# A change to a kernel

A Trainium2 kernel in raw Bass. Each change is traced through the code before it is run; then its result is given, and at the end why.

## The inputs

From the reference program:

~~~python
D_MODEL = 1024
BATCH = 1
SEQ = 256
DEPTH = 2
N_META = 16
EPS = 1e-6
SSD_D_INNER = 2 * D_MODEL
SSD_HEAD_DIM = 64
SSD_HEADS = SSD_D_INNER // SSD_HEAD_DIM
SSD_GROUPS = 8
SSD_HPG = SSD_HEADS // SSD_GROUPS
SSD_STATE = 128
SSD_CONV = 4
SSD_CHUNK = 128
SSD_CONV_DIM = SSD_D_INNER + 2 * SSD_GROUPS * SSD_STATE
SSD_IN_DIM = SSD_D_INNER + SSD_CONV_DIM + SSD_HEADS
MLA_HEADS = 16
MLA_NOPE = 64
MLA_ROPE = 32
MLA_V = 64
MLA_QK = MLA_NOPE + MLA_ROPE
MLA_Q_RANK = 384
MLA_KV_RANK = 256
MLA_IN_DIM = MLA_Q_RANK + MLA_KV_RANK + MLA_ROPE
ROPE_THETA = 10000.0
ATTN_BLOCK = 128
D_FF = 4 * D_MODEL
N_SSD_LAYERS = (DEPTH + 1) // 2
N_MLA_LAYERS = DEPTH // 2
N_MEM = 256
RMS_EPS = 1e-6
N_SUBNORMS = 6
ML_HEADS = 4
ML_QK_DIM = D_MODEL // 2 // ML_HEADS
ML_V_DIM = D_MODEL // ML_HEADS
ML_CHUNK = 64
ML_GATE_CAP = 15.0
ML_IN_WIDTH = 2 * ML_HEADS * ML_QK_DIM + 2 * D_MODEL + 2 * ML_HEADS
SB_HEADS = 16
SB_HEAD_DIM = D_MODEL // SB_HEADS
SB_BLOCK = 128
XA_HEADS = 4
def setup_inputs(seed=0):
    out = dict(first_inputs(seed))
    for name, value in second_inputs(seed + 1).items():
        if name != "x":
            out[name + "_2"] = value
    return out
def setup_inputs(seed=0):
    import zlib
    import numpy as np
    out = dict(_drawn_inputs(seed))
    spreads = {}
    factors = {'ssd_norm': 2.672,
     'mla_q_a_norm': 8.0,
     'mla_kv_a_norm': 8.0,
     'mla_q_norm': 8.0,
     'mla_k_norm': 8.0,
     'mem_norm_gain_2': 28.159,
     'ml_head_gain_2': 51.136,
     'norm_gains_2': 4.818}
    for name, (base, spread) in spreads.items():
        noise = np.random.default_rng([zlib.crc32(name.encode()), seed]).standard_normal(out[name].shape)
        drawn = base * np.exp(spread * noise) if base else spread * noise
        out[name] = __import__('jax').numpy.asarray(drawn.astype(out[name].dtype))
    for name, factor in factors.items():
        out[name] = (out[name] * factor).astype(out[name].dtype)
    return out
~~~

## The kernel

This version passes the check below. Parts that the changes do not touch are left out, as marked.

~~~python
from contextlib import ExitStack
import concourse.bass as bass
from concourse import mybir
ALU = mybir.AluOpType
ACT = mybir.ActivationFunctionType
AX = mybir.AxisListType
F32 = mybir.dt.float32
F32R = mybir.dt.float32r
T1 = 272
T2 = 256
NMETA = 16
TILES = [(0, 16), (16, 128), (144, 128)]
# ... lines 13 to 27 stand in the diff
    "mlain": (1, 6, 8), "wqb": (1, 16, 3), "wk": (1, 8, 2), "wv": (1, 8, 2), "mlao": (1, 8, 8),
    "gate": (1, 1, 8), "mlin": (1, 24, 8), "mlo": (1, 8, 8), "sbqkv": (1, 24, 8), "sbo": (1, 8, 8),
    "xq0": (1, 8, 8), "xkv0": (1, 16, 8), "xo0": (1, 8, 8), "xq1": (1, 8, 8), "xkv1": (1, 16, 8), "xo1": (1, 8, 8),
    "gu0": (1, 44, 8), "gu1": (1, 44, 8),
# ... lines 32 to 37 left out
class Program:
    def __init__(self, sem):
        self.sem = sem
        self.queues = {e: [] for e in ("pe", "act", "dve", "pool", "sp")}
        self.seen = {e: {} for e in self.queues}
        self.stage("init")
    def stage(self, name):
        self.cur = {e: [self.sem(f"{e}_{name}"), 0] for e in ("pe", "act", "dve", "pool")}
    def do(self, e, fn, waits, inc=True):
        q = self.queues[e]
        seen = self.seen[e]
        for w in flat(waits):
            s, n = w
            if seen.get(s.name, 0) < n:
                seen[s.name] = n
                q.append(waiting(s, n))
        if not inc:
            q.append(fn)
            return None
        c = self.cur[e]
        c[1] += 1
        q.append(counting(fn, c[0]))
        return (c[0], c[1])
def waiting(s, n):
    return lambda eng: eng.wait_ge(s, n)
# ... lines 63 to 75 left out
        self.free = []
        self.tok = None
# ... lines 78 to 81 left out
    def next(self):
        s = self.slots[self.n % len(self.slots)]
        self.n += 1
        return s
def build_program(nc, cpack, xin, memin, W, out, plan, record):
    with ExitStack() as ctx:
# ... lines 88 to 90 left out
        def sem(name):
            return ctx.enter_context(nc.semaphore(tag + name))
        P = Program(sem)
        cp = sb("cp", [128, NCOL])
        def cc(name, i=0, w=None, p0=0, p1=128):
            a, full = COLS[name]
            return cp[p0:p1, a + i:a + i + (full - i if w is None else w)]
        X = sb("X", [128, 8, T1])
        HNH = sb("HNH", [128, 8, T1], F32R)
        HNL = sb("HNL", [128, 8, T1], F32R)
        ASH = sb("ASH", [128, 16, T1], F32R)
# ... lines 102 to 119 left out
        def mm(o, l, r, start, stop, waits=(), inc=True, skip=False):
            return P.do("pe", lambda e: e.matmul(o, l, r, start=start, stop=stop, skip_group_check=skip), waits, inc)
        def tp(o, i, waits=(), inc=True):
            n = i.shape[0]
            idn = cc("ident", 0, n, 0, n)
            return P.do("pe", lambda e: e.transpose(o, i, idn), waits, inc)
        def act(o, i, f, waits=(), scale=1.0, bias=0.0, accum=None):
            if f == ACT.Tanh:
                tables("exp_and_others")
            if accum is None:
                return P.do("act", lambda e: e.activation(o, i, f, bias=bias, scale=scale), waits)
            return P.do("act", lambda e: e.activation(o, i, f, bias=bias, scale=scale, accum_out=accum), waits)
        def tt(eng, o, a, b, op, waits=()):
            return P.do(eng, lambda e: e.tensor_tensor(o, a, b, op), waits)
        def ts(eng, o, a, s1, op0, s2=None, op1=None, waits=()):
            if op1 is None:
                return P.do(eng, lambda e: e.tensor_scalar(o, a, s1, None, op0), waits)
            return P.do(eng, lambda e: e.tensor_scalar(o, a, s1, s2, op0, op1), waits)
        def stt(eng, o, a, s, b, op0, op1, waits=()):
            return P.do(eng, lambda e: e.scalar_tensor_tensor(out=o, in0=a, scalar=s, in1=b, op0=op0, op1=op1), waits)
        def copy(eng, o, a, waits=()):
            if eng == "act":
                return act(o, a, ACT.Copy, waits)
            return P.do(eng, lambda e: e.tensor_copy(o, a), waits)
        def recip(o, a, waits=()):
            return P.do("dve", lambda e: e.reciprocal(o, a), waits)
        def red(o, a, op, negate, waits=()):
            return P.do("dve", lambda e: e.tensor_reduce(o, a, AX.X, op, negate=negate), waits)
        def mset(eng, o, v, waits=()):
            return P.do(eng, lambda e: e.memset(o, v), waits)
        def bc(ap, n):
            return ap.unsqueeze(1).broadcast_to([ap.shape[0], n, ap.shape[1]])
# ... lines 152 to 165 stand in the diff
                aset[0] = name
                P.queues["act"].append(lambda e: e.preload_act_table_set(name))
        LOGS = "natural_log_exp_and_others"
# ... lines 169 to 172 left out
        def load(i):
# ... lines 174 to 176 left out
            dma(RAW[:, i % NRAW, 0:kc * 128], W[name][r, m], s_raw[i % NRAW], w)
        def high_part(i):
# ... lines 179 to 181 left out
            t = act(wh, raw, ACT.Copy, [(s_raw[i % NRAW], 16 * (i // NRAW + 1)),
                                        used_tok[i - NWS] if i >= NWS else None])
            hi_tok[i] = t
        def low_part(i):
# ... lines 186 to 189 left out
            split_tok[i] = tt("dve", wl, raw, wh.bitcast(F32), ALU.subtract, [hi_tok[i]])
        def piece(name, r, m):
            i = st["use"]
            st["use"] += 1
            if record is not None:
                record.append((name, r, m))
# ... lines 196 to 201 stand in the diff
                    st["load"] += 1
                if st["hi"] < min(i + LEAD + 1, len(plan)) and st["hi"] < st["load"]:
                    high_part(st["hi"])
# ... lines 205 to 209 left out
        def block(name, m, xs, T, rows=(0,)):
            b = dring.next()
            o = b.ap[:, 0:T]
            n = 0
            for r in rows:
                i = piece(name, r, m)
                kc = WSHAPE[name][2]
                for k in range(kc):
                    xh, xl, tx = xs[n]
# ... lines 219 to 229 left out
        def split_x(src, g, h, l, waits, lo_eng="dve"):
            if g is None:
                t = act(h, src, ACT.Copy, waits)
                return tt(lo_eng, l, src, h.bitcast(F32), ALU.subtract, [t] + list(waits))
            t = act(h, src, ACT.Copy, waits, scale=g)
            return stt(lo_eng, l, src, g, h.bitcast(F32), ALU.mult, ALU.subtract, [t] + list(waits))
        class Sums:
            def __init__(self, T, ahead=True):
                if ahead:
                    tables(LOGS)
                self.T, self.b, self.n, self.pend, self.tok = T, nring.next(), 0, [], None
            def feed(self, a, tok):
                q = SQring.next()
                p = a.shape[0]
                t = act(q.ap[0:p, 0:self.T], a, ACT.Square, [tok, q.free])
                self.pend.append((q, p, t))
                if len(self.pend) > 2:
                    self.product(False)
            def product(self, last):
                q, p, t = self.pend.pop(0)
                self.tok = mm(self.b.ap[:, 0:self.T], cc("ones", 0, 128, 0, p), q.ap[0:p, 0:self.T],
                              self.n == 0, last, [t, self.b.free if self.n == 0 else None])
                q.free = [self.tok]
                self.n += 1
            def table(self, D, ring=Rring):
                while self.pend:
                    self.product(len(self.pend) == 1)
                r = ring.next()
                ra = r.ap[:, 0:self.T]
                tables(LOGS)
                t = act(ra, self.b.ap[:, 0:self.T], ACT.Ln, [self.tok, r.free, t_cp], scale=1.0 / D, bias=cc("eps"))
                r.tok = act(ra, ra, ACT.Exp, [t], scale=-0.5)
                self.r, self.D = r, D
            def refined(self):
                r = self.r
                r.tok = newton(r.ap[:, 0:self.T], self.b.ap[:, 0:self.T], self.D, r.tok)
                self.b.free = [r.tok]
                return r
            def end(self, D, ring=Rring):
                self.table(D, ring)
                return self.refined()
        def inv_rms(chunks, D, T, ring=Rring):
            sums = Sums(T)
            for a, tok in chunks:
                sums.feed(a, tok)
            return sums.end(D, ring)
        def newton(r, ss, D, t, dst=None):
            w = tring.next()
            wa = w.ap[0:r.shape[0], 0:r.shape[1]]
            t = stt("dve", wa, ss, 1e-6 * D, r, ALU.add, ALU.mult, [t, w.free])
            t = stt("dve", wa, wa, -0.5 / D, r, ALU.mult, ALU.mult, [t])
# ... lines 281 to 298 stand in the diff
                if self.first and self.first[0] == (name, m):
                    b = self.first[1]
                    self.first = None
                    return b
                return block(name, m, self.xs, self.T)
        def half_tanh(u, T, tok):
            e = tring.next()
            return e, act(e.ap[:, 0:T], u, ACT.Tanh, [tok, e.free])
        def run(coros, of=None):
            for c in list(coros):
                if next(c, "end") == "end":
                    (coros if of is None else of).remove(c)
        def finish(coros):
            while coros:
                run(coros)
        scr_free = [[]]
        P.stage("ssd")
# ... lines 316 to 341 left out
        btk = carve(2, 128)
        EE = carve(2, 512)
        CE = carve(512)
        STA = carve(2, 256)
        ni = NormIn("lnmix", 0, 0, T1)
        for c in range(8):
            ni.feed(c)
        xs, R = ni.start("dt", 0)
        Rt = R.ap[:, 0:T1]
        t_pad = mset("pool", U[:, :, 0:3], 0.0)
        t_pad = ts("pool", cc("convw"), cc("convw"), 0.5, ALU.mult, waits=[t_cp])
# ... lines 353 to 356 left out
        b.free = [t]
        t = ts("dve", u, u, cc("dtb", 0, 1, 0, 32), ALU.add, waits=[t, t_cp])
        t = act(dtT[0:32, 1, :], u, ACT.Abs, [t])
        t = act(dtT[0:32, 1, :], dtT[0:32, 1, :], ACT.Exp, [t], scale=-1.0)
        t1 = act(dtT[0:32, 2, :], dtT[0:32, 1, :], ACT.Ln, [t], bias=cc("one", 0, 1, 0, 32))
        t2 = ts("dve", dtT[0:32, 3, :], dtT[0:32, 1, :], 1.0, ALU.add, waits=[t])
        t3 = stt("dve", dtT[0:32, 4, :], dtT[0:32, 3, :], -1.0, dtT[0:32, 1, :], ALU.add, ALU.subtract, [t2, t1])
# ... lines 364 to 370 left out
        def dt_core():
# ... lines 372 to 385 left out
            for i, (o, L) in enumerate(TILES):
                t2 = copy("dve", acs[0:L, i, :], b.ap[0:L, 64 * i:64 * i + 32], [t])
                if i < 2:
                    t2 = tt("dve", dte[0:L, i, :], b.ap[0:L, 64 * i + 32:64 * i + 64], acs[0:L, i, :],
                            ALU.subtract, [t2])
                    t3 = act(dte[0:L, i, :], dte[0:L, i, :], ACT.Exp, [t2])
# ... lines 392 to 396 left out
        yfree = [[], []]
        ufree = [[], []]
        nU = [0]
        s_free = {"cbm": [[], []], "xdt": [[], []], "xdd": [[], []], "btk": [[], []], "EE": [[], []], "CE": [],
# ... lines 401 to 407 left out
        def conv_block(ch, b, dst, w):
# ... lines 409 to 414 left out
            t = act(va, U[:, j, 3:3 + T1], ACT.Identity, [t, v.free], scale=cc("convw", 96 + ch, 1),
                    bias=cc("convb", ch, 1))
# ... lines 417 to 425 left out
        def ssd_core(g, G, gtok, s):
            y = YB[:, s]
            ytok = [None, None]
            sttok = None
            prep = {}
            def prepare(i):
# ... lines 432 to 434 left out
                mm(b.ap[0:L, 0:L], G[:, 2, o:o + L], G[:, 3, o:o + L], True, True, [b.free, gtok[2], gtok[3]],
                   inc=False)
                tp(b.ap[0:L, 128:256], G[:, 0, o:o + L], [gtok[0]], inc=False)
                t = tp(b.ap[0:L, 256:384], G[:, 1, o:o + L], [gtok[1]])
                if i < 2:
                    t = tp(b.ap[0:L, 384:512], G[:, 2, o:o + L])
                a = aring.next()
                for h in range(4):
                    ta = mm(a.ap[:, 128 * h:128 * h + L],
                            adk[0:L, i, 4 * g + h:4 * g + h + 1].broadcast_to([L, 128]),
                            cc("tri", 0, L, 0, L), True, True, [a.free, dtd["tok"]], inc=(h == 3))
                t1 = tt("dve", cbm[0:L, q, 0:L], b.ap[0:L, 0:L], cc("tri", 0, L, 0, L), ALU.mult,
                        [t, s_free["cbm"][q]])
                xd = xdt[0:L, q, :].rearrange("p (h d) -> p h d", h=4)
                t2 = tt("dve", xd, b.ap[0:L, 128:384].rearrange("p (h d) -> p h d", h=4),
# ... lines 450 to 456 stand in the diff
                b.free = [t3, t2]
                tce = None
                A4 = a.ap[:, :].rearrange("p (h l) -> p h l", h=4)
                if i:
                    te = act(CE[:, :], a.ap[:, :], ACT.Exp, [ta, s_free["CE"]])
                    tce = tt("pool", CE[:, :].rearrange("p (h l) -> p h l", h=4),
                             CE[:, :].rearrange("p (h l) -> p h l", h=4), bc(G[:, 3, o:o + L], 4), ALU.mult,
                             [te])
                    ta = te
                E4 = EE[:, q, :].rearrange("p (h l) -> p h l", h=4)
                for h in range(4):
                    td = act(E4[0:L, h, 0:L], A4[0:L, h, 0:L], ACT.Relu, [ta, s_free["EE"][q]], scale=-1.0,
                             bias=acs[0:L, i, 4 * g + h:4 * g + h + 1])
                a.free = [td]
                te = act(E4[0:L, :, 0:L], E4[0:L, :, 0:L], ACT.Exp, [td], scale=-1.0)
                prep[i] = [te, t2, t3, tce, t1]
# ... lines 473 to 480 left out
            def apply(i):
                o, L = TILES[i]
                q = (3 * g + i) % 2
                tm, t2, t3, tce, _ = prep[i]
                yb = aring.next()
                E4 = EE[:, q, :].rearrange("p (h l) -> p h l", h=4)
                for h in range(4):
                    o_ = yb.ap[64 * (h % 2):64 * (h % 2) + 64, 128 * (h // 2):128 * (h // 2) + L]
                    t = mm(o_, xdt[0:L, q, 64 * h:64 * h + 64], E4[0:L, h, 0:L], True, i == 0,
                           [yb.free, tm, t2], inc=(h == 3 and i == 0))
                    if i:
                        t = mm(o_, STA[:, i - 1, 64 * h:64 * h + 64], CE[:, 128 * h:128 * h + 128], False, True,
                               [sttok, tce], inc=(h == 3))
                s_free["EE"][q] = [t]
                s_free["xdt"][q] = [t]
                if i:
                    s_free["CE"] = [t]
                    s_free["STA"][i - 1] = [t]
                sbk = ts_ = None
                if i < 2:
                    sbk = aring.next()
                    ts_ = mm(sbk.ap[:, 0:256], btk[0:L, i, :], xdd[0:L, i, :], True, True, [sbk.free, t3])
                    s_free["xdd"][i] = [ts_]
                    s_free["btk"][i] = [ts_]
                prep[i] = (yb, t, sbk, ts_)
            def take(i):
# ... lines 507 to 520 stand in the diff
                                bl(dec[:, 4 * g:4 * g + 4], 64), ALU.mult, [s_free["STA"][1], dtd["tok"]])
# ... lines 522 to 527 stand in the diff
            weigh(0)
            prepare(1)
            yield
            apply(0)
            weigh(1)
            yield
            take(0)
            yield
            apply(1)
            prepare(2)
            yield
            take(1)
            weigh(2)
            yield
            apply(2)
            yield
            take(2)
            t = tt("dve", y[:, :, :], y[:, :, :], G[:, 4:6, :], ALU.mult, [ytok, gtok[4], gtok[5]])
            gfree[g % 3] = [t]
            yield
            sums = Sums(T1, False)
            for c in range(2):
                sums.feed(y[:, c, :], t)
            yield
            yield
            sums.table(256)
            yield
            r = sums.refined()
            yield
            vs = []
            for c in range(2):
                v = tring.next()
                tv = tt("dve", v.ap[:, 0:T1], y[:, c, :], r.ap[:, 0:T1], ALU.mult, [r.tok, v.free])
                vs.append((v, tv))
            for c in range(2):
                v, tv = vs[c]
                ca = 2 * g + c
                t2 = split_x(v.ap[:, 0:T1], cc("ssdn", ca, 1), ASH[:, ca, 0:T1], ASL[:, ca, 0:T1],
# ... lines 566 to 568 left out
            r.free = [tv]
            yfree[s] = [tv]
        as_tok = [None] * 16
        def silu_end(v, e, te, dst, w, gtok, j):
# ... lines 573 to 579 stand in the diff
                silu_end(*late.pop())
            if len(fresh) > keep:
                v, t, cu, dst, w, gt_, j = fresh.pop(0)
                t = taps(v, t, cu)
                e, te = half_tanh(v.ap[:, 0:T1], T1, t)
                late.append((v, e, te, dst, w, gt_, j))
        for g in range(8):
            s = g % 2
            u = g % 3
            G = G6[:, u]
            gtok = [None] * 6
            for j in range(6):
                b = block("ssd", 6 * g + j, xs, T1)
                if j < 4:
                    ch = 2 * g + j if j < 2 else (16 + g if j == 2 else 24 + g)
                    v, t, cu = conv_block(ch, b, G[:, j, :], gfree[u])
# ... lines 596 to 608 left out
        R.free = [gtok[5]]
        def down_to_x(name, xs, T, t0, rows=(0,), scale=None, ni=None, between=None):
# ... lines 611 to 633 left out
        ni = NormIn("lnmlp", 0, 0, T1)
# ... lines 635 to 637 left out
        def mlp(layer, ni, nxt):
            P.stage(f"mlp{layer}")
            xs, R = ni.start(f"up{layer}", 0)
# ... lines 641 to 645 left out
            def up(q):
                for j in range(8):
# ... lines 648 to 654 left out
                    toks[c] = split_x(va, None, ASH[:, c, 0:T1], ASL[:, c, 0:T1], [t, as_free[c]])
                    v.free = [toks[c]]
                hn["free"] = [b.tok]
            def down(q, ni=None):
                ax = [(ASH[:, c, 0:T1], ASL[:, c, 0:T1], toks[c]) for c in range((q % 2) * 8, (q % 2) * 8 + 8)]
                t = down_to_x(f"down{layer}", ax, T1, 0, rows=(q,), scale=R2, ni=ni)
# ... lines 661 to 666 left out
            down(1)
            up(3)
            down(2)
# ... lines 670 to 675 stand in the diff
        at[0] = 0
        done = [xt[7]]
        ql = carve(5, T1)
# ... lines 679 to 684 left out
        xs, R = ni.start("mlain", 0)
        Rt = R.ap[:, 0:T1]
        qtok = []
        for j in range(6):
            b = ni.block("mlain", j)
            if j < 5:
                t = tt("dve", ql[:, j, :], b.ap[:, 0:T1], Rt, ALU.mult, [b.tok, R.tok])
                qtok.append(t)
# ... lines 693 to 697 left out
        R.free = [t]
# ... lines 699 to 724 left out
        b.free = [t]
        t_rc = tt("dve", RC[:, 3:6], RC[:, 0:3], RC[:, 0:3], ALU.mult, [t])
        t_ksq = act(kpr[64:96, 1, :], kpr[64:96, 0, :], ACT.Square, [t_kpe])
        t = ts("dve", kpr[64:128, 0, :], kpr[64:128, 0, :], cc("kn", 0, 1, 64, 128), ALU.mult, waits=[t_ksq])
        v = tring.next()
        t3 = tt("dve", v.ap[64:96, 0:T1], kpr[96:128, 0, :], cc("sin", 0, T1, 96, 128), ALU.mult, [t, v.free])
        t4 = tt("dve", kpr[64:96, 0, :], kpr[64:96, 0, :], cc("cos", 0, T1, 64, 96), ALU.mult, [t])
        t_kpr = tt("dve", kpr[64:96, 0, :], kpr[64:96, 0, :], v.ap[64:96, 0:T1], ALU.add, [t3, t4])
        v.free = [t_kpr]
# ... lines 734 to 758 left out
        coros = []
        for c in range(8):
# ... lines 761 to 765 left out
            coros = [v_core(c, s, tv)]
# ... lines 767 to 774 left out
        Rkv.free = [tn]
        finish(coros)
        RK = carve(T1)
        b = ksum["b"]
        t = act(RK[0:16, :], b.ap[0:16, 0:T1], ACT.Ln, [ksum["t"]], scale=1.0 / 96, bias=cc("eps", 0, 1, 0, 16))
        t = act(RK[0:16, :], RK[0:16, :], ACT.Exp, [t], scale=-0.5)
        t_rk = newton(RK[0:16, :], b.ap[0:16, 0:T1], 96, t)
        b.free = [t_rk]
# ... lines 783 to 785 left out
        P.stage("mla_attn")
        PB = TMP
        obank = {}
        SS = carve(2, 432)
        PT = carve(2, 656)
        MX = carve(2, 12)
# ... lines 792 to 797 stand in the diff
            v = tring.next()
            t = stt("dve", Q[0:96, :], bq.ap[0:96, 0:T1], cc("qn", 0, 1, 0, 96), cc("cos", 0, T1, 0, 96), ALU.mult,
                    ALU.mult, [tq, qfree[u]])
            t2 = stt("dve", v.ap[64:96, 0:T1], bq.ap[96:128, 0:T1], cc("qn", 0, 1, 96, 128),
# ... lines 802 to 805 left out
            tn = tt("dve", Q[64:96, :], Q[64:96, :], v.ap[64:96, 0:T1], ALU.add, [t, t2])
            v.free = [tn]
            bk = aring.next()
            t = mm(bk.ap[0:96, 0:T1], cc("ident", h, 1, 0, 16).broadcast_to([16, 96]), RK[0:16, :], True, True,
                   [t_rk, bk.free])
            t1 = stt("dve", Kt[0:64, h, :], Kt[0:64, h, :], cc("kn", 0, 1, 0, 64), bk.ap[0:64, 0:T1], ALU.mult,
# ... lines 812 to 814 left out
            ktok[h] = [t1, t2]
# ... lines 816 to 829 left out
            mm(ba.ap[0:16, 0:16], Q[0:96, 0:16], K[0:96, 0:16], True, True, [tn, ktok[h], ba.free], inc=False)
            ta = mm(ba.ap[:, 16:160], Q[0:96, 16:144], K[0:96, 0:144], True, True)
            bb = aring.next()
            tb = mm(bb.ap[:, 0:272], Q[0:96, 144:272], K[0:96, 0:272], True, True, [bb.free])
            qfree[u] = [tb]
            S = SS[:, s, :]
            M = MX[:, s, :]
            segs = [(0, 16, 0, 16, ba, 0, cc("msk2", 144, 16, 0, 16)),
                    (1, 128, 16, 144, ba, 16, cc("msk2", 128)),
                    (2, 128, 160, 272, bb, 0, cc("msk2"))]
            tr = []
            for n, Lq, c0, w, bk, k0, msk in segs:
                t = stt("dve", S[0:Lq, c0:c0 + w], bk.ap[0:Lq, k0:k0 + w], RH[0:Lq, u, 6 + n:7 + n], msk, ALU.mult,
                        ALU.add, [ta, tb, sfree[s], t_rh])
                bk.free = [t]
                t = red(M[0:Lq, n:n + 1], S[0:Lq, c0:c0 + w], ALU.max, True, [t])
                tr.append(t)
            te = []
            for n, Lq, c0, w, bk, k0, msk in segs:
# ... lines 849 to 857 stand in the diff
            tp(b0.ap[0:16, 16:144], S[:, 16:32], inc=False)
            t0 = tp(b0.ap[0:16, 144:272], S[:, 160:176])
            b1 = aring.next()
            tp(b1.ap[:, 0:128], S[:, 32:160], [b1.free], inc=False)
            tp(b1.ap[:, 128:256], S[:, 176:304], inc=False)
            t1 = tp(b1.ap[:, 256:384], S[:, 304:432])
            sfree[s] = [t1]
            T_ = PT[:, s, :]
            t2 = copy("act", T_[0:16, 0:272], b0.ap[0:16, 0:272], [t0, pfree[s]])
            b0.free = [t2]
            t3 = copy("act", T_[:, 272:656], b1.ap[:, 0:384], [t1])
            b1.free = [t3]
            yield
# ... lines 871 to 904 left out
        ni = NormIn("lnmlp", 1, 0, T1)
# ... lines 906 to 909 left out
        Y = carve(8, T2)
        MR = carve(8, T2)
        MX2 = sb("MX2", [128, 16])
        RM = sb("RM", [128, T2])
# ... lines 914 to 918 left out
        t_mem = (s_in[2], 16)
        yf = {"free": list(xt)}
        kvf = {"free": list(xt)}
        ni = mlp(1, ni, ("ng", 0, NMETA, T2))
        def post(name, ax, gi, nxt, filler=()):
            toks = []
            sums = Sums(T2)
            for m in range(8):
                b = block(name, m, ax, T2)
                t = copy("dve", Y[:, m, :], b.ap[:, 0:T2], [b.tok, yf["free"]])
                b.free = [t]
                toks.append(t)
                sums.feed(Y[:, m, :], t)
            return b.tok, post_norm(toks, sums, gi, nxt, filler)
        def post_norm(toks, sums, gi, nxt, filler=()):
            filler = list(filler)
            for f in filler[:2]:
                f()
# ... lines 937 to 952 stand in the diff
            yf["free"] = ft
            return ni
        def transposed(src, tsrc, dst, wfree, eng="dve"):
# ... lines 956 to 958 left out
            t2 = copy(eng, dst, b.ap[:, 0:256].rearrange("p (i d) -> p i d", i=2), [t, wfree])
# ... lines 960 to 962 left out
        ktk = [None] * 8
        vtk4 = [None] * 8
        vpend = []
# ... lines 966 to 971 stand in the diff
        def k_block(layer, m):
            def f():
                b = block(f"xkv{layer}", m, mx, T2)
                ktk[m] = tt("dve", KM[:, m, :], b.ap[:, 0:T2], RM[:, :], ALU.mult, [b.tok, t_rm, kvf["free"]])
# ... lines 976 to 984 left out
        def v_block(layer, c):
            def f():
                b = block(f"xkv{layer}", 8 + c, mx, T2)
                v = tring.next()
                v.tok = tt("dve", v.ap[:, 0:T2], b.ap[:, 0:T2], RM[:, :], ALU.mult, [b.tok, v.free, t_rm])
# ... lines 990 to 996 left out
        def cross(layer, ni, filler, nxt):
# ... lines 998 to 1001 left out
            xs, R = ni.start(f"xq{layer}", 0)
# ... lines 1003 to 1005 left out
            S = carve(2, 2, T2)
# ... lines 1007 to 1011 left out
            def core(h, s, tq):
# ... lines 1013 to 1019 left out
                M = MX2[:, 8 * s:8 * s + 8]
                t1 = red(M[:, 0:2], ba.ap[:, :].rearrange("p (i m) -> p i m", i=2), ALU.max, True, [t, sf[s]])
                t1 = ts("dve", M[:, 2:4], M[:, 0:2], 1.0 / 16, ALU.mult, waits=[t1])
                for i in range(2):
                    t2 = act(S[:, s, i, :], ba.ap[:, 256 * i:256 * i + 256], ACT.Exp, [t1, sf[s]], scale=1.0 / 16,
                             bias=M[:, 2 + i:3 + i], accum=M[:, 4 + i:5 + i])
                ba.free = [t2]
                t3 = recip(M[:, 6:8], M[:, 4:6], [t2])
                for i in range(2):
                    t4 = ts("dve", S[:, s, i, :], S[:, s, i, :], M[:, 6 + i:7 + i], ALU.mult, waits=[t3])
# ... lines 1030 to 1046 left out
                t3 = split_x(bo.ap[:, :].rearrange("p (c q) -> p c q", c=2), None, ASH[:, 2 * h:2 * h + 2, 0:T2],
# ... lines 1048 to 1050 left out
            coros = []
# ... lines 1052 to 1068 left out
        def ffn(layer, ni, nxt):
            P.stage(f"ffn{layer}")
            xs, R = ni.start(f"gu{layer}", 0)
            toks = [None] * 16
            yt = [None] * 8
            def up(q):
                c0, n = QUART[q]
                for j in range(n):
# ... lines 1077 to 1082 left out
                    e, te = half_tanh(va, T2, t)
# ... lines 1084 to 1092 left out
            def down(q, sums=None):
                c0, n = QUART[q]
# ... lines 1095 to 1120 left out
            sums = Sums(T2)
            down(3, sums)
            return post_norm(yt, sums, layer * 6 + 5, nxt)
        P.stage("mlstm")
# ... lines 1125 to 1129 left out
        wk = carve(2, 4)
        E3 = carve(2, 384)
        EBm = carve(2, T2)
# ... lines 1133 to 1161 stand in the diff
            wkd["t"] = copy("dve", wk[:, :, :], b.ap[:, 0:8].rearrange("p (i h) -> p i h", i=2), [t])
            b.free = [wkd["t"]]
            yield
# ... lines 1165 to 1168 left out
        ebf = [[], []]
        sof = [[], []]
        hhf = [[], []]
# ... lines 1172 to 1180 stand in the diff
            td = ts("dve", E[:, 256:384], bb.ap[:, 128:256], wk[:, 1, h:h + 1], ALU.subtract, 0.0, ALU.max)
            te = act(E, E, ACT.Exp, [td], scale=-1.0)
            tm = tt("pool", E, E, cc("m384"), ALU.mult, [te])
            teb = act(EBm[:, s, :], bb.ap[:, 256:512], ACT.Exp, [td, t, ebf[s]], scale=-1.0)
            bb.free = [teb, td]
# ... lines 1186 to 1188 left out
            mm(bs.ap[:, 0:256], k[:, 0:128], q, True, True, [tkq, bs.free], inc=False)
            t = mm(bs.ap[:, 256:384], k[:, 128:256], q[:, 128:256], True, True)
            kqf[s] = [t]
            tE = stt("dve", E, bs.ap[:, 0:384], 128 ** -0.5, E, ALU.mult, ALU.mult, [t, tm])
            bs.free = [tE]
            yield
            yield
# ... lines 1196 to 1206 left out
            B = EBm[:, s, :]
            dn = tring.next()
            t3 = act(dn.ap[:, 0:T2], bd.ap[:, 0:256], ACT.Abs, [t2, dn.free])
            bd.free = [t3]
            t3 = tt("dve", dn.ap[:, 0:T2], dn.ap[:, 0:T2], B, ALU.max, [t3, teb])
            ebf[s] = [t3]
            t3 = recip(dn.ap[:, 0:T2], dn.ap[:, 0:T2], [t3])
# ... lines 1214 to 1218 left out
            yield
            sums = Sums(T2, False)
            for c in range(2):
                sums.feed(H[:, c, :], t4)
            yield
            sums.table(256)
            yield
            r = sums.refined()
            for c in range(2):
                t5 = stt("dve", H[:, c, :], H[:, c, :], cc("hg", 2 * h + c, 1), r.ap[:, 0:T2], ALU.mult, ALU.mult,
# ... lines 1229 to 1231 left out
            sof[s] = [t5]
            t6 = split_x(H, None, ASH[:, 2 * h:2 * h + 2, 0:T2], ASL[:, 2 * h:2 * h + 2, 0:T2],
                         [t5, as_free[2 * h], as_free[2 * h + 1]])
# ... lines 1235 to 1243 stand in the diff
            for j in range(6):
                b = block("mlin", 6 * h + j, xs, T2)
                if j < 2:
# ... lines 1247 to 1251 left out
                else:
                    v = tring.next()
                    t = stt("dve", v.ap[:, 0:T2], b.ap[:, 0:T2], 0.5, Rt, ALU.mult, ALU.mult, [b.tok, v.free])
                    e, te = half_tanh(v.ap[:, 0:T2], T2, t)
                    tso = ts("dve", SO[:, s, j - 4, :], e.ap[:, 0:T2], 0.5, ALU.mult, 0.5, ALU.add, [te, sof[s]])
                    e.free = [tso]
                    v.free = [te]
                b.free = [t]
                run(coros)
                if j in (3, 4):
# ... lines 1262 to 1264 left out
                    tvs.append(tb)
                if j == 2:
                    tv0 = t
# ... lines 1268 to 1275 stand in the diff
            fill.pop(0)()
            run(coros)
        ax = [(ASH[:, c, 0:T2], ASL[:, c, 0:T2], mtok[c]) for c in range(8)]
        t, ni = post("mlo", ax, 1, ("ng", 2, NMETA, T2), fill)
        for c in range(8):
            as_free[c] = [t]
        ni = cross(0, ni, [k_block(1, m) for m in range(8)], ("ng", 4, NMETA, T2))
        ni = ffn(0, ni, ("ng", 6, NMETA, T2))
        P.stage("sb")
# ... lines 1285 to 1291 left out
        xs, R = ni.start("sbqkv", 0)
# ... lines 1293 to 1299 left out
        def sb_core(c, s, tqk, tv):
# ... lines 1301 to 1313 left out
            for e in range(2):
                z, t = zs[e]
                L = Ls[:, s, e, :]
                t1 = act(L, z.ap[:, 0:384], ACT.Abs, [t, lf[s][e]])
                t1 = act(L, L, ACT.Exp, [t1], scale=-1.0)
                t1 = act(L, L, ACT.Ln, [t1], bias=cc("one"))
                t1 = stt("dve", L, z.ap[:, 0:384], 0.0, L, ALU.max, ALU.add, [t1])
                t1 = tt("pool", L, L, cc("s384"), ALU.mult, [t1])
# ... lines 1322 to 1325 left out
            for e in range(2):
                z, t = zs[e]
                L = Ls[:, s, e, :]
                mm(z.ap[:, 0:256], cc("ntge"), L[:, 0:256], False, False, [tl[e]], inc=False, skip=True)
                mm(z.ap[:, 256:384], cc("ntge"), L[:, 256:384], False, True, inc=False, skip=True)
                t = mm(z.ap[:, 128:256], cc("nones"), L[:, 256:384], False, True, skip=True)
                lf[s][e] = [t]
                Wt = Ws[:, s, e, :]
                t = tt("dve", Wt, z.ap[:, 0:384], cc("n384"), ALU.add, [t, wf[s][e]])
                z.free = [t]
                tw.append(act(Wt, Wt, ACT.Exp, [t]))
            yield
            ob = aring.next()
            for e in range(2):
                o = ob.ap[64 * e:64 * e + 64, :]
                Wt = Ws[:, s, e, :]
                mm(o[:, 0:256], vtk3[:, s, 0, 64 * e:64 * e + 64], Wt[:, 0:256], True, False,
                   [tb, tw[e], ob.free], inc=False, skip=True)
                t = mm(o[:, 128:256], vtk3[:, s, 1, 64 * e:64 * e + 64], Wt[:, 256:384], False, True, skip=True)
                wf[s][e] = [t]
            vk3[s] = [t]
# ... lines 1347 to 1356 stand in the diff
                    t = stt("dve", QK[:, s, 0, :], b.ap[:, 0:T2], 0.125, Rt, ALU.mult, ALU.mult,
                            [b.tok, R.tok, qkf[s]])
                elif j == 1:
                    tqk = t = tt("dve", QK[:, s, 1, :], b.ap[:, 0:T2], Rt, ALU.mult, [b.tok, qkf[s]])
                else:
                    tv = t = tt("dve", vT3[:, s, :], b.ap[:, 0:T2], Rt, ALU.mult, [b.tok, v3f[s]])
# ... lines 1363 to 1368 stand in the diff
        while coros:
            fill.pop(0)()
            run(coros)
        ax = [(ASH[:, c, 0:T2], ASL[:, c, 0:T2], stok[c]) for c in range(8)]
        t, ni = post("sbo", ax, 7, ("ng", 8, NMETA, T2), fill)
        for c in range(8):
            as_free[c] = [t]
        ni = cross(1, ni, (), ("ng", 10, NMETA, T2))
        ffn(1, ni, None)
        for c in range(8):
            dma(out[:, c, :], X[:, c, NMETA:T1], s_out, [xt[c]])
        P.queues["sp"].append(lambda e: e.wait_ge(s_out, 128))
# ... lines 1381 to 1408 left out
def kernel(**inputs):
# ... lines 1410 to 1483 left out
    one = np.ones((128, 128), np.float32)
# ... lines 1485 to 1538 left out
~~~

## The check

Each version is built for the chip and then run in the instruction-level simulator with its race detector on. The run must end, and the outputs must be finite and agree with the reference within bounds. A version can fail by a data race, a semaphore race, a deadlock, NaN or inf, wrong values, a read of memory that it has not written, or a refusal by the build. The simulator fills memory that was never written with NaN and refuses most reads of bytes that still belong to an earlier tile.

## Change 1, to the kernel above

~~~diff
--- before.py
+++ after.py
@@ -13,15 +13,17 @@
 QUART = [(0, 6), (6, 6), (12, 5), (17, 5)]
 COLS = {}
 _at = 0
-for _n, _w in [("eps", 1), ("one", 1), ("ident", 128), ("tri", 128), ("ntge", 128), ("nones", 128), ("ones", 128),
+for _n, _w in [("eps", 1), ("one", 1), ("lnmix", 16), ("ones", 128), ("ident", 128), ("tri", 128), ("convw", 128),
+               ("convb", 32), ("dtb", 1), ("alog", 1), ("ssdd", 16), ("ssdn", 16), ("lnmlp", 16),
+               ("ntge", 128), ("nones", 128),
                ("m384", 384), ("s384", 384), ("n384", 384), ("msk2", 272), ("sel", 31),
                ("cos", 272), ("sin", 272), ("onerow", 256),
-               ("lnmix", 16), ("lnmlp", 16), ("convw", 128), ("convb", 32), ("dtb", 1), ("alog", 1), ("ssdd", 16),
-               ("ssdn", 16), ("qan", 3), ("kvan", 2), ("qn", 1), ("kn", 1), ("memn", 8), ("ng", 96), ("gatb", 1),
+               ("qan", 3), ("kvan", 2), ("qn", 1), ("kn", 1), ("memn", 8), ("ng", 96), ("gatb", 1),
                ("hg", 8)]:
     COLS[_n] = (_at, _w)
     _at += _w
 NCOL = _at
+NFIRST = COLS["ntge"][0]
 WSHAPE = {
     "dt": (1, 1, 8), "ssd": (1, 48, 8), "ssdo": (2, 8, 8),
     "up0": (1, 32, 8), "down0": (4, 8, 8), "up1": (1, 32, 8), "down1": (4, 8, 8),
@@ -152,14 +154,15 @@
         def bl(ap, n):
             return ap.unsqueeze(2).broadcast_to([ap.shape[0], ap.shape[1], n])
         s_in = [sem(f"s_in{i}") for i in range(3)]
+        s_x = [sem(f"s_x{i}") for i in range(4)]
         s_raw = [sem(f"s_raw{i}") for i in range(NRAW)]
         s_out = sem("s_out")
         def dma(o, i, s, waits=()):
             P.do("sp", lambda e: e.dma_start(o, i).then_inc(s, 16), waits, inc=False)
-        dma(cp[:, :], cpack, s_in[0])
-        dma(X[:, :, :], xin, s_in[1])
+        dma(cp[:, 0:NFIRST], cpack[:, 0:NFIRST], s_in[0])
+        for i in range(4):
+            dma(X[:, 2 * i:2 * i + 2, :], xin[:, 2 * i:2 * i + 2, :], s_x[i])
         t_cp = (s_in[0], 16)
-        t_x = (s_in[1], 16)
         aset = [""]
         def tables(name):
             if aset[0] != name:
@@ -196,6 +199,8 @@
                 split_tok[i] = None
                 return i
             assert plan[i] == (name, r, m)
+            if i == 1:
+                dma(cp[:, NFIRST:], cpack[:, NFIRST:], s_in[1])
             while st["hi"] < min(i + LEAD + 1, len(plan)) or st["lo"] < min(i + LEAD_LO + 1, len(plan)):
                 while st["load"] < len(plan) and (st["load"] < NRAW or st["load"] - NRAW in split_tok):
                     load(st["load"])
@@ -281,18 +286,29 @@
             t = stt("dve", r if dst is None else dst, wa, 1.5, r, ALU.add, ALU.mult, [t])
             w.free = [t]
             return t
-        xt = [t_x] * 8
+        xt = [(s_x[c // 2], 16) for c in range(8)]
         hn = {"free": []}
         class NormIn:
             def __init__(self, gname, gi, t0, T):
-                self.g, self.t0, self.T, self.xs, self.sums = (gname, gi), t0, T, [], Sums(T)
+                self.g, self.t0, self.T, self.xs, self.owed, self.sums = (gname, gi), t0, T, [], None, Sums(T)
             def feed(self, c):
                 gname, gi = self.g
                 x = X[:, c, self.t0:self.t0 + self.T]
                 h, l = HNH[:, c, 0:self.T], HNL[:, c, 0:self.T]
-                self.xs.append((h, l, split_x(x, cc(gname, gi * 8 + c, 1), h, l, [xt[c], t_cp, hn["free"]])))
+                g = cc(gname, gi * 8 + c, 1)
+                w = [xt[c], t_cp, hn["free"]]
+                t = act(h, x, ACT.Copy, w, scale=g)
                 self.sums.feed(x, xt[c])
+                self.low()
+                self.owed = (x, g, h, l, t, w)
+            def low(self):
+                if self.owed:
+                    x, g, h, l, t, w = self.owed
+                    self.owed = None
+                    t = stt("dve", l, x, g, h.bitcast(F32), ALU.mult, ALU.subtract, [t] + w)
+                    self.xs.append((h, l, t))
             def start(self, name, m):
+                self.low()
                 self.first = ((name, m), block(name, m, self.xs, self.T))
                 return self.xs, self.sums.end(1024, Lring)
             def block(self, name, m):
@@ -450,7 +466,7 @@
                         bl(dtk[0:L, i, 4 * g:4 * g + 4], 64), ALU.mult, [s_free["xdt"][q], dtd["tok"]])
                 t3 = None
                 if i < 2:
-                    t3 = copy("dve", btk[0:L, i, :], b.ap[0:L, 384:512], [s_free["btk"][i]])
+                    t3 = copy("act", btk[0:L, i, :], b.ap[0:L, 384:512], [s_free["btk"][i]])
                     t3b = tt("dve", xdd[0:L, i, :].rearrange("p (h d) -> p h d", h=4), xd,
                              bl(dte[0:L, i, 4 * g:4 * g + 4], 64), ALU.mult, [t2, s_free["xdd"][i]])
                     t3 = [t3, t3b]
@@ -507,14 +523,9 @@
                 nonlocal sttok
                 o, L = TILES[i]
                 yb, t, sbk, ts_ = prep[i]
-                for c in range(2):
-                    ty = stt("dve", y[:, c, o:o + L], G[:, c, o:o + L], cc("ssdd", 2 * g + c, 1),
-                             yb.ap[:, 128 * c:128 * c + L], ALU.mult, ALU.add, [t, yfree[s], gtok[c]])
-                    ytok[c] = ty
-                yb.free = [ty]
                 if i < 2:
                     if i == 0:
-                        sttok = copy("dve", STA[:, 0, :], sbk.ap[:, 0:256], [ts_, s_free["STA"][0]])
+                        sttok = copy("act", STA[:, 0, :], sbk.ap[:, 0:256], [ts_, s_free["STA"][0]])
                     else:
                         v = STA[:, 1, :].rearrange("p (h d) -> p h d", h=4)
                         tv = tt("dve", v, STA[:, 0, :].rearrange("p (h d) -> p h d", h=4),
@@ -522,6 +533,11 @@
                         sttok = tt("dve", STA[:, 1, :], STA[:, 1, :], sbk.ap[:, 0:256], ALU.add, [tv, ts_])
                         s_free["STA"][0] = [s_free["STA"][0], tv]
                     sbk.free = [sttok]
+                for c in range(2):
+                    ty = stt("dve", y[:, c, o:o + L], G[:, c, o:o + L], cc("ssdd", 2 * g + c, 1),
+                             yb.ap[:, 128 * c:128 * c + L], ALU.mult, ALU.add, [t, yfree[s], gtok[c]])
+                    ytok[c] = ty
+                yb.free = [ty]
             yield
             prepare(0)
             yield
@@ -573,7 +589,6 @@
             gtok[j] = stt("dve", dst, e.ap[:, 0:T1], 1.0, v.ap[:, 0:T1], ALU.add, ALU.mult, [te, w])
             e.free = v.free = [gtok[j]]
         coros = [dt_core()]
-        run(coros)
         fresh = []
         def ripen(keep=1):
             if late:
@@ -670,6 +685,8 @@
             ni = NormIn(*nxt)
             down(3, ni)
             return ni
+        for e in ("pe", "act", "dve", "pool"):
+            P.queues[e].append(waiting(s_in[1], 16))
         ni = mlp(0, ni, ("lnmix", 1, 0, T1))
         P.stage("mla")
         tables("natural_log_exp_and_others")
@@ -792,6 +809,7 @@
         sfree = [[], []]
         pfree = [[], []]
         RH = carve(3, 16)
+        t_mx = mset("pool", MX[:, :, 4:5], 1.0, done)
         def q_core(h, s, bq, tq):
             u = h % 3
             Q = Qt[:, u, :]
@@ -849,9 +867,9 @@
                 te.append(act(S[0:Lq, c0:c0 + w], S[0:Lq, c0:c0 + w], ACT.Exp, [tr[n]], bias=M[0:Lq, n:n + 1],
                               accum=M[0:Lq, 4 + n:5 + n]))
             yield
+            tr = recip(M[:, 8:11], M[:, 4:7], [te, t_mx])
             for n, Lq, c0, w, bk, k0, msk in segs:
-                t = recip(M[0:Lq, 8 + n:9 + n], M[0:Lq, 4 + n:5 + n], [te[n]])
-                t = ts("dve", S[0:Lq, c0:c0 + w], S[0:Lq, c0:c0 + w], M[0:Lq, 8 + n:9 + n], ALU.mult, waits=[t])
+                t = act(S[0:Lq, c0:c0 + w], S[0:Lq, c0:c0 + w], ACT.Copy, [tr], scale=M[0:Lq, 8 + n:9 + n])
             yield
             b0 = aring.next()
             tp(b0.ap[0:16, 0:16], S[0:16, 0:16], [t, b0.free], inc=False)
@@ -937,16 +955,21 @@
             r = sums.end(1024)
             ni = NormIn(*nxt) if nxt else None
             ft = []
+            def add(m, t):
+                d = X[:, m, NMETA:T1]
+                xt[m] = tt("pool" if m % 2 else "dve", d, d, Y[:, m, :], ALU.add, [t, xt[m]])
+                ft.append(xt[m])
+                if ni:
+                    ni.feed(m)
             for m in range(8):
                 if m + 2 < len(filler):
                     filler[m + 2]()
                 t = stt("dve", Y[:, m, :], Y[:, m, :], cc("ng", gi * 8 + m, 1), r.ap[:, 0:T2], ALU.mult, ALU.mult,
                         [r.tok, toks[m], t_cp])
-                d = X[:, m, NMETA:T1]
-                xt[m] = tt("pool" if m % 2 else "dve", d, d, Y[:, m, :], ALU.add, [t, xt[m]])
-                ft.append(xt[m])
-                if ni:
-                    ni.feed(m)
+                if m:
+                    add(m - 1, tprev)
+                tprev = t
+            add(7, t)
             for f in filler[10:]:
                 f()
             r.free = [t]
@@ -966,6 +989,8 @@
         def mem_split():
             mx.clear()
             for c in range(8):
+                if c:
+                    yield
                 tok = split_x(MR[:, c, :], cc("memn", c, 1), ASH[:, 8 + c, 0:T2], ASL[:, 8 + c, 0:T2],
                               [t_mem, as_free[8 + c]])
                 mx.append((ASH[:, 8 + c, 0:T2], ASL[:, 8 + c, 0:T2], tok))
@@ -1133,29 +1158,31 @@
         SO = carve(2, 2, T2)
         HH = carve(2, 2, T2)
         xs, R = ni.start("gate", 0)
-        Rm = inv_rms([(MR[:, c, :], t_mem) for c in range(8)], 1024, T2)
-        t_rm = copy("dve", RM[:, :], Rm.ap[:, 0:T2], [Rm.tok])
-        Rm.free = [t_rm]
         Rt = R.ap[:, 0:T2]
         b = ni.block("gate", 0)
         g = [gt[:, i, :] for i in range(6)]
         t = tt("dve", g[0][0:64, :], b.ap[0:64, 0:T2], Rt[0:64, :], ALU.mult, [b.tok, R.tok])
         b.free = [t]
-        t = ts("dve", g[0][0:64, :], g[0][0:64, :], cc("gatb", 0, 1, 0, 64), ALU.add, waits=[t])
-        t = act(g[0][0:64, :], g[0][0:64, :], ACT.Tanh, [t], scale=1.0 / 15)
-        t = ts("dve", g[0][0:64, :], g[0][0:64, :], 15.0, ALU.mult, waits=[t])
-        t = copy("dve", g[1][0:4, :], g[0][32:36, :], [t])
-        t1 = act(g[2][0:4, :], g[1][0:4, :], ACT.Abs, [t])
-        t1 = act(g[2][0:4, :], g[2][0:4, :], ACT.Exp, [t1], scale=-1.0)
-        t1 = act(g[2][0:4, :], g[2][0:4, :], ACT.Ln, [t1], bias=cc("one", 0, 1, 0, 4))
-        t1 = stt("dve", g[1][0:4, :], g[1][0:4, :], 0.0, g[2][0:4, :], ALU.min, ALU.subtract, [t1])
-        one_r = cc("onerow", 0, 256, 0, 4)
-        t1 = P.do("dve", lambda e: e.tensor_tensor_scan(g[3][0:4, :], one_r, g[1][0:4, :], 0.0, ALU.mult, ALU.add), [t1])
-        t_w = tt("dve", g[2][0:4, :], g[0][0:4, :], g[3][0:4, :], ALU.subtract, [t1])
-        t_m = P.do("dve", lambda e: e.tensor_tensor_scan(g[4][0:4, :], one_r, g[2][0:4, :], 0.0, ALU.mult, ALU.max), [t_w])
-        t_bm = tt("dve", g[5][0:4, :], g[3][0:4, :], g[4][0:4, :], ALU.add, [t_m])
+        t_gate = t
         wkd = {}
         def gate_core():
+            t = ts("dve", g[0][0:64, :], g[0][0:64, :], cc("gatb", 0, 1, 0, 64), ALU.add, waits=[t_gate])
+            t = act(g[0][0:64, :], g[0][0:64, :], ACT.Tanh, [t], scale=1.0 / 15)
+            yield
+            t = ts("dve", g[0][0:64, :], g[0][0:64, :], 15.0, ALU.mult, waits=[t])
+            t = copy("dve", g[1][0:4, :], g[0][32:36, :], [t])
+            t1 = act(g[2][0:4, :], g[1][0:4, :], ACT.Abs, [t])
+            t1 = act(g[2][0:4, :], g[2][0:4, :], ACT.Exp, [t1], scale=-1.0)
+            t1 = act(g[2][0:4, :], g[2][0:4, :], ACT.Ln, [t1], bias=cc("one", 0, 1, 0, 4))
+            yield
+            t1 = stt("dve", g[1][0:4, :], g[1][0:4, :], 0.0, g[2][0:4, :], ALU.min, ALU.subtract, [t1])
+            one_r = cc("onerow", 0, 256, 0, 4)
+            t1 = P.do("dve", lambda e: e.tensor_tensor_scan(g[3][0:4, :], one_r, g[1][0:4, :], 0.0, ALU.mult, ALU.add), [t1])
+            t_w = tt("dve", g[2][0:4, :], g[0][0:4, :], g[3][0:4, :], ALU.subtract, [t1])
+            t_m = P.do("dve", lambda e: e.tensor_tensor_scan(g[4][0:4, :], one_r, g[2][0:4, :], 0.0, ALU.mult, ALU.max), [t_w])
+            t_bm = tt("dve", g[5][0:4, :], g[3][0:4, :], g[4][0:4, :], ALU.add, [t_m])
+            wkd.update(m=t_m, bm=t_bm)
+            yield
             b = aring.next()
             tp(b.ap[:, 0:4], g[2][0:4, 0:128], [t_w, b.free], inc=False)
             t = tp(b.ap[:, 4:8], g[2][0:4, 128:256])
@@ -1172,9 +1199,9 @@
         mtok = [None] * 8
         def ml_core(h, s, tkq, tvs, tso):
             bb = aring.next()
-            mm(bb.ap[:, 0:256], cc("ident", h, 1, 0, 4).broadcast_to([4, 128]), g[4][0:4, :], True, True, [t_m, bb.free],
+            mm(bb.ap[:, 0:256], cc("ident", h, 1, 0, 4).broadcast_to([4, 128]), g[4][0:4, :], True, True, [wkd["m"], bb.free],
                inc=False)
-            t = mm(bb.ap[:, 256:512], cc("ident", h, 1, 0, 4).broadcast_to([4, 128]), g[5][0:4, :], True, True, [t_bm])
+            t = mm(bb.ap[:, 256:512], cc("ident", h, 1, 0, 4).broadcast_to([4, 128]), g[5][0:4, :], True, True, [wkd["bm"]])
             E = E3[:, s, :]
             td = ts("dve", E[:, 0:256], bb.ap[:, 0:256], wk[:, 0, h:h + 1], ALU.subtract, 0.0, ALU.max,
                     [t, e3f[s], wkd["t"]])
@@ -1235,9 +1262,9 @@
             hhf[s] = [t6]
             mtok[2 * h] = mtok[2 * h + 1] = t6
         coros = [gate_core()]
+        ms = mem_split()
+        msum = Sums(T2, False)
         for h in range(4):
-            if h == 2:
-                mem_split()
             s = h % 2
             tvs = []
             pend = None
@@ -1268,8 +1295,19 @@
                 if j == 3:
                     tv1 = t
                 hn["free"] = [b.tok]
+                if h == 0:
+                    msum.feed(MR[:, j, :], t_mem)
+                    if j == 5:
+                        for c in (6, 7):
+                            msum.feed(MR[:, c, :], t_mem)
+                if h > 1:
+                    next(ms, None)
             R.free = [t]
             finish(coros)
+            if h == 0:
+                Rm = msum.end(1024)
+                t_rm = copy("dve", RM[:, :], Rm.ap[:, 0:T2], [Rm.tok])
+                Rm.free = [t_rm]
             coros = [ml_core(h, s, tkq, tvs, tso)]
         fill = [k_block(0, m) for m in range(8)] + [v_block(0, m) for m in range(8)]
         while coros:
@@ -1347,10 +1385,9 @@
             stok[c] = split_x(ob.ap[:, 0:T2], None, ASH[:, c, 0:T2], ASL[:, c, 0:T2], [t, as_free[c]])
             ob.free = [stok[c]]
         coros = []
+        ms = mem_split()
         for c in range(8):
             s = c % 2
-            if c == 4:
-                mem_split()
             for j in range(3):
                 b = ni.block("sbqkv", 3 * c + j)
                 if j == 0:
@@ -1363,6 +1400,8 @@
                 b.free = [t]
                 hn["free"] = [b.tok]
                 run(coros)
+                if c > 3:
+                    next(ms, None)
             coros.append(sb_core(c, s, tqk, tv))
         R.free = [t]
         fill = [v_block(1, m) for m in range(8)]
~~~

### Trace

**Step 1. Inventory of the hunks, in order.**
- COLS: reordered, with a first part (`eps` to `lnmlp`) and the rest from `ntge`; `NFIRST` is new.
- Input DMAs: `cp[:, 0:NFIRST]` on `s_in[0]`; X in four parts on `s_x[0..3]`.
- `piece`: at `i == 1` the rest of cp is loaded on `s_in[1]`.
- `xt` and `NormIn`: per-chunk tokens; the HNL write is owed and done one feed later.
- `prepare`: the `btk` copy out of `b.ap[0:L, 384:512]` moves from dve to act.
- `take`: the y update moves last; the STA[0] copy moves to act.
- `run(coros)` after `dt_core` is removed.
- Before `mlp(0)`: a wait on `s_in[1]` in four queues.
- `mla_attn`: `t_mx` memset of MX column 4, one `recip`, scaling on act.
- `post_norm`: the X add is delayed by one m.
- `mem_split` becomes a generator; `gate_core` takes in the gate chain; the memory norm becomes `msum`, fed inside `h == 0`.
- The sb loop steps `ms`.

**Step 2. Split constants.** Is a late constant read before its wait? Printed uses before `mlp(0, ...)` are `lnmix`, `ones`, `eps`, `dtb`, `one`, `convw`, `convb`, `tri`, `ident`, `ssdd`, `ssdn` and `lnmlp`. All lie below `ntge`. Afterwards `P.queues[e].append(waiting(s_in[1], 16))` stands in pe, act, dve and pool ahead of every later instruction. The DMA is issued on sp behind weight loads that do not need that wait, so no cycle appears. The two cp ranges are disjoint. `s_in[1]` has a single printed increment of 16.

**Step 3. X parts.** Chunk 0 waits `s_x[0]`, chunk 3 `s_x[1]`, chunk 7 `s_x[3]`, each for 16. The slices `2*i:2*i+2` cover chunks 0 to 7. Each semaphore carries one DMA, so the mixed-count hazard that the Trainium skill describes under "DMA: Bandwidth & Descriptors" does not arise.

**Step 4. NormIn owed part.** feed(0) owes chunk 0, feed(1) pays it, and feed(7) leaves chunk 7, which `start` pays through `self.low()` before `block`. Thus xs has eight entries in order. The owed stt waits `[t] + w`, with the act token and `hn["free"]` captured at feed time. Can X[c] be overwritten first? The next writer of X[c] comes after matmuls that consume all of xs, so the read of X precedes it.

**Step 5. The `btk` copy in `prepare`.** The writer is `t = tp(b.ap[0:L, 384:512], G[:, 2, o:o + L])`, on pe. The reader is now `copy("act", btk[0:L, i, :], b.ap[0:L, 384:512], [s_free["btk"][i]])`. Does anything make act wait for t?

The wait list holds only `s_free["btk"][i]`. At g = 0, i = 0 this is `[]`, from `"btk": [[], []]`. `do` emits waits only for listed tokens, so no `wait_ge` precedes the activation.

On dve the old copy stood behind `t1 = tt("dve", cbm..., [t, s_free["cbm"][q]])`, which put the wait for t into the dve queue. That wait does not exist in the act queue. The other listed act work in this `prepare` (`te` on CE, `td` on EE with `ta`) is issued after the copy.

**Step 6. Could an earlier act wait cover t?** t's count on the pe semaphore is made inside this same `prepare` call, and the printed lines between that transpose and the copy put nothing on act. Any token act waited on earlier was issued before t and has a smaller count. At g = 0, i = 0 the earlier act waits belong to projections, conv and dt work. At i = 1, act's latest wait in this group's printed code is `ta` of prepare(0), still below prepare(1)'s t. At g = 1, `s_free["btk"][0]` is the `ts_` matmul of g = 0, also older. So no trip has an order between the transpose's write and act's read.

The engines run independently, as the Trainium skill's architecture page states. Its PSUM page says that a TensorE write and a ScalarE read of the same bank and quadrant at the same time is a `PSUM_COLLISION`. The four products written to bank b may also still be in flight while act reads it. This is an unordered write and read of PSUM, repeated in every group for i = 0 and 1.

**Step 7. `take` after the reorder.** The act copy `sttok` waits `[ts_, s_free["STA"][0]]`, so its own read is ordered. At i = 1, tv on dve reads STA[0] with waits `[s_free["STA"][1], dtd["tok"]]`, and no sttok. Is this a second gap? Between apply(1) and take(1) stands `prepare(2)`, whose dve `t1` waits for a pe token issued after apply(1)'s matmuls; those waited for sttok. MATMULs complete in program order, by the Trainium skill's TensorE page. The chain act, pe, dve therefore orders tv; this one closes. `sbk.free` takes the act token, and `s_free["STA"][0]` gains tv for the next group.

**Step 8. `dt_core`.** Its first run now falls inside the g loop. The lines that run coros there are left out, so the number of steps before `dtd["tok"]` is needed cannot be counted; nothing is concluded from it.

**Step 9. `mla_attn`.** `recip(M[:, 8:11], M[:, 4:7], [te, t_mx])` reads all 128 rows. Columns 5 and 6 are written by accumulations with 128 rows; column 4 only by 16, and the memset gives the other 112 rows 1.0 for both s. `tr` orders the act scalings, and the last act token t stands for all three, by the in-order queue.

**Step 10. Later hunks.** `add(m - 1, tprev)` runs for m = 1 to 7, then `add(7, t)`: eight adds. `mem_split` needs eight `next` calls; h = 2, 3 give 12, and c = 4 to 7 give 12. `msum` is fed j = 0 to 5 and then 6 and 7, and ends after `finish(coros)`, before ml_core's Sums; `t_rm` is set before k_block runs. `wkd["m"]` and `wkd["bm"]` are set by the `run(coros)` calls inside `h == 0`, before the first ml_core starts.

**Step 11. Weighing.** The one firm fault is the act copy of `btk` without the transpose's token, on every schedule unordered and met at g = 0, prepare(0). If act really runs early, it could also read a bank never written or hold stale values, but the missing order is the cause and the detector is on. The forecast is a data race on the PSUM tile b between pe and act.

Verdict before the run: it fails with a data race (chance of passing: 4 in 100).

### Result

The version failed with a data race.

~~~text
PsumBankConflict: PSUM bank conflict (core 0): Activation READ(pb5) and the earlier PE WRITE(pb5) both use PSUM bank 5, partitions 0-31, and nothing orders them: the earlier instruction is PE instruction #213 and engine Activation is only synchronized with PE instructions through #212.
Prior Instruction I-1348 :  PE Matmult wait:S[dve_ssd]>=62 out=[dt.float32@pb5_set:[[512, 16], [1, 16]]] in=[dt.float32@SCR_set+1366:[[16128, 128], [1, 16]], dt.float32@SCR_set+1094:[[16128, 128], [1, 16]]] start_tensor_calc=True stop_tensor_calc=True tile_size=(128, 32) tile_position=(0, 0) 
Current Instruction I-15165 : ACT Activation out=[dt.float32@SCR_set+9831:[[16128, 16], [1, 128]]] in=[dt.float32@pb5_set+384:[[512, 16], [1, 128]], 0, 1, 0] func=ActivationFunctionType.Copy  update:S[act_ssd]++1
~~~

## Trying a fix

Steps 5 and 6 found it: ACT reads pb5+384 over 16 partitions, the `btk` copy of tile 0. PE #213 is the `cbm` product, whose wait is dve_ssd>=62; ACT knows PE only through #212. The copy needs `t`. MX's accumulation likewise omits `t_mx`.

~~~diff
--- before.py
+++ after.py
@@ -467,5 +467,5 @@
                 t3 = None
                 if i < 2:
-                    t3 = copy("act", btk[0:L, i, :], b.ap[0:L, 384:512], [s_free["btk"][i]])
+                    t3 = copy("act", btk[0:L, i, :], b.ap[0:L, 384:512], [t, s_free["btk"][i]])
                     t3b = tt("dve", xdd[0:L, i, :].rearrange("p (h d) -> p h d", h=4), xd,
                              bl(dte[0:L, i, 4 * g:4 * g + 4], 64), ALU.mult, [t2, s_free["xdd"][i]])
@@ -865,5 +865,5 @@
             te = []
             for n, Lq, c0, w, bk, k0, msk in segs:
-                te.append(act(S[0:Lq, c0:c0 + w], S[0:Lq, c0:c0 + w], ACT.Exp, [tr[n]], bias=M[0:Lq, n:n + 1],
+                te.append(act(S[0:Lq, c0:c0 + w], S[0:Lq, c0:c0 + w], ACT.Exp, [tr[n], t_mx], bias=M[0:Lq, n:n + 1],
                               accum=M[0:Lq, 4 + n:5 + n]))
             yield
~~~

For i < 2, `t` is the last transpose into b, behind the product and the other transposes, so act starts after all of them. `t_mx` puts the pool memset of column 4 before act's accumulation writes there. Both tokens come from work that does not wait on these activations, so no cycle or new count arises. The remaining risk is a later fault that the early stop hid, in `dt_core` stepping or ring reuse in left-out lines. Chance of passing: 85 in 100.

The patched version failed with a data race.

~~~text
PsumBankConflict: PSUM bank conflict (core 0): Activation READ(pb5) and the earlier DVE READ(pb5) both use PSUM bank 5, partitions 0-31, and nothing orders them: the earlier instruction is DVE instruction #67 and engine Activation is only synchronized with DVE instructions through #64. Two engines may not access one 2048-byte PSUM bank within the same 32-partition quadrant at the same time, reads included and whether or not their bytes overlap (here partitions 0-15 on DVE and 0-15 on Activation): the bank is one single-ported RAM per partition and the hardware does not arbitrate. On trn2 the NEFF runs to completion and NRT reports TRAINIUM_NC_ERROR_TYPE_PSUM_COLLISION (NRT_EXEC_COMPLETED_WITH_ERR, code 1004), a colliding read can return corrupted data and a colliding Activation or DVE write is mostly dropped; measured for every pairing of a PE write, an Activation read or write and a DVE read or write in one block, clean across quadrants and across banks. Order the two with a semaphore wait, or put them on different banks. (neuron-cc's scheduler fences such pairs, in a pass concourse
~~~

### A second try, on top of the first

The first fault is gone and one that it hid shows: the wait for `t` ordered the copy behind PE, but not behind DVE. The message, cut at its end, pairs Activation's READ of pb5 with DVE READ #67; Activation knows DVE only through #64. In `prepare`, DVE reads bank b twice before the copy: `t1` takes columns 0:L, `t2` columns 128:384. ACT then reads 384:512 of the same bank, waiting for neither. Disjoint columns do not help within one bank and quadrant, reads included. Moving the copy from "dve" to "act" set this off, since the DVE queue had kept all three reads apart. A repair must put the copy after both reads. `t2` is the later DVE token, so it covers `t1` too, and the copy stays on act. `take` reads yb and sbk, separate banks.

~~~diff
--- before.py
+++ after.py
@@ -467,5 +467,5 @@
                 t3 = None
                 if i < 2:
-                    t3 = copy("act", btk[0:L, i, :], b.ap[0:L, 384:512], [t, s_free["btk"][i]])
+                    t3 = copy("act", btk[0:L, i, :], b.ap[0:L, 384:512], [t, t2, s_free["btk"][i]])
                     t3b = tt("dve", xdd[0:L, i, :].rearrange("p (h d) -> p h d", h=4), xd,
                              bl(dte[0:L, i, 4 * g:4 * g + 4], 64), ALU.mult, [t2, s_free["xdd"][i]])
~~~

With `t2` awaited, both DVE reads of b are over before act touches it. The `t3b` product that follows reads SBUF only, and `b.free = [t3, t2]` holds the next user back until the copy and the reads are done. `t2` is issued earlier and depends on older tokens, so no cycle is added. The risk left is a third fault, in the delayed `dt_core` or in lines left out, that both early stops hid. Chance of passing: 86 in 100.

The patched version passed the check.

The run confirms that waiting for `t` and `t2` cures the copy's conflicts; the patched version was not run on a chip. The copy stays on act, now behind the `t1` and `t2` reads. "A repair must put the copy after both reads" is false: the message also allows different banks, and dve could wait for the copy instead. The `t_mx` hunk adds an order at another place; no run tested it alone.

## Why change 1 failed

The rule is on the Trainium skill's PSUM page: two engines on one bank and quadrant at once raise `PSUM_COLLISION`, reads against reads included. It decides both faults: act against the PE writes, then act against the dve reads. Before the change, `t1` had already made the dve queue wait for `t`, and one engine made all three reads of `b`. The fault is real on a chip too: act could collide, or read before the transpose landed.

The trace in hindsight. The forecast before the first run was right, by the right cause: steps 5 and 6 decided it. The message pairs the read with the matmul into `b`, among the "four products" step 6 named.

Steps 5 and 6 did not see that act's read is also unordered against the dve reads of bank `b`, so they missed the second fault, which the run of the first try showed. Step 11 is therefore false where it calls the missing transpose token "the one firm fault".

Step 9 is incomplete in "the memset gives the other 112 rows 1.0": it does, but it also writes the 16 rows of column 4 that act accumulates. The Exp waited for `tr[n]` only, so the printed lines leave its order against the pool memset open; the first try adds `t_mx` there, and no run tested that gap alone. Step 8 left its question open, since it turns on left-out lines. The patched version passed with the hunks of steps 7, 8 and 10 as they stood, so the check found no fault in them.

To carry over. When an instruction moves to another engine, list the waits its old queue had already made through neighbours, and check that something still orders the instruction after the writer. Check too that it is ordered, before or after, against every other engine's reads and writes of the same PSUM bank and quadrant; add a wait only where no existing chain gives that order.
